# A change to a kernel

A Trainium2 kernel in Tile. Each change is traced through the code before it is run; then its result is given, and at the end why.

## The inputs

From the reference program:

~~~python
D_MODEL = 1024
BATCH = 1
SEQ = 256
DEPTH = 2
N_MIXERS = 2
N_CONV_LAYERS = (DEPTH + 1) // 2
N_ATTN_LAYERS = DEPTH // 2
D_FF = 2816
CONV_WIDTH = 31
N_HEADS = 16
HEAD_DIM = D_MODEL // N_HEADS
D_ATTN = N_HEADS * HEAD_DIM
BLOCK_Q = 128
RMS_EPS = 1e-6
LN_EPS = 1e-5
kernel_name = "macaron_conv_stickbreaking_hybrid"
_first_inputs = setup_inputs
_narrow_inputs = setup_inputs
_drawn_inputs = setup_inputs
def setup_inputs(seed: int = 0) -> dict:
    key = jax.random.key(seed)
    ks = jax.random.split(key, 16)
    f32 = jnp.float32
    nrm = lambda k, shape, scale: jax.random.normal(k, shape, f32) * scale
    return {
        "x": jax.random.normal(ks[0], (BATCH, SEQ, D_MODEL), f32),
        "norm_g": 1.0 + nrm(ks[1], (DEPTH, 3, D_MODEL), 0.01),
        "final_g": 1.0 + nrm(ks[2], (D_MODEL,), 0.01),
        "ffn_w_in": nrm(ks[3], (DEPTH, 2, D_MODEL, 2 * D_FF), D_MODEL ** -0.5),
        "ffn_w_out": nrm(ks[4], (DEPTH, 2, D_FF, D_MODEL), D_FF ** -0.5),
        "conv_w_pw1": nrm(ks[5], (N_CONV_LAYERS, D_MODEL, 2 * D_MODEL), D_MODEL ** -0.5),
        "conv_b_pw1": nrm(ks[6], (N_CONV_LAYERS, 2 * D_MODEL), 0.01),
        "conv_w_dw": nrm(ks[7], (N_CONV_LAYERS, CONV_WIDTH, D_MODEL), CONV_WIDTH ** -0.5),
        "conv_b_dw": nrm(ks[8], (N_CONV_LAYERS, D_MODEL), 0.01),
        "conv_ln_g": 1.0 + nrm(ks[9], (N_CONV_LAYERS, D_MODEL), 0.01),
        "conv_ln_b": nrm(ks[10], (N_CONV_LAYERS, D_MODEL), 0.01),
        "conv_w_pw2": nrm(ks[11], (N_CONV_LAYERS, D_MODEL, D_MODEL), D_MODEL ** -0.5),
        "conv_b_pw2": nrm(ks[12], (N_CONV_LAYERS, D_MODEL), 0.01),
        "attn_w_qkv": nrm(ks[13], (N_ATTN_LAYERS, D_MODEL, 3 * D_ATTN), D_MODEL ** -0.5),
        "attn_w_o": nrm(ks[14], (N_ATTN_LAYERS, D_ATTN, D_MODEL), D_ATTN ** -0.5),
    }
def setup_inputs(seed=0):
    import zlib
    import numpy as np
    out = dict(_first_inputs(seed))
    spreads = {}
    factors = {'norm_g': 4.982,
     'final_g': 31.096,
     'conv_b_pw1': 8.0,
     'conv_b_dw': 14.248,
     'conv_ln_g': 38.644,
     'conv_ln_b': 40.73,
     'conv_b_pw2': 28.108}
    for name, (base, spread) in spreads.items():
        noise = np.random.default_rng([zlib.crc32(name.encode()), seed]).standard_normal(out[name].shape)
        drawn = base * np.exp(spread * noise) if base else spread * noise
        out[name] = __import__('jax').numpy.asarray(drawn.astype(out[name].dtype))
    for name, factor in factors.items():
        out[name] = (out[name] * factor).astype(out[name].dtype)
    return out
def setup_inputs(seed=0):
    out = dict(_narrow_inputs(seed))
    wider = {'final_g': 6.31, 'conv_ln_g': 5.26, 'conv_ln_b': 5.12, 'conv_b_pw2': 5.22}
    for name, times in wider.items():
        mean = out[name].mean()
        out[name] = (mean + times * (out[name] - mean)).astype(out[name].dtype)
    return out
def setup_inputs(seed=0):
    import zlib
    import numpy as np
    out = dict(_drawn_inputs(seed))
    spreads = {}
    factors = {}
    for name, (base, spread) in spreads.items():
        noise = np.random.default_rng([zlib.crc32(name.encode()), seed]).standard_normal(out[name].shape)
        drawn = base * np.exp(spread * noise) if base else spread * noise
        out[name] = __import__('jax').numpy.asarray(drawn.astype(out[name].dtype))
    for name, factor in factors.items():
        out[name] = (out[name] * factor).astype(out[name].dtype)
    return out
~~~

## The kernel

This version passes the check below.

~~~python
from contextlib import ExitStack
import concourse.bass as bass
import concourse.tile as tile
from concourse import mybir
from concourse.masks import make_identity
from concourse._compat import with_exitstack
F32 = mybir.dt.float32
F32R = mybir.dt.float32r
BF16 = mybir.dt.bfloat16
AF = mybir.ActivationFunctionType
ALU = mybir.AluOpType
P = 128
D = 1024
KD = D // P
T = 2
DFF = 2816
NJ = DFF // 256
TAPS = 31
HEADS = 16
NPAIR = HEADS // 2
RMS_EPS = 1e-6
LN_EPS = 1e-5
NEG = -1.0e30
@with_exitstack
def trunk_kernel(
    ctx: ExitStack,
    tc: tile.TileContext,
    x, norm_g, final_g, ffn_w_in, ffn_w_out,
    conv_w_pw1, conv_b_pw1, conv_w_dw, conv_b_dw, conv_ln_g, conv_ln_b,
    conv_w_pw2, conv_b_pw2, attn_w_qkv, attn_w_o,
    out,
):
    nc = tc.nc
    const = ctx.enter_context(tc.tile_pool(name="const", bufs=1))
    rawp = ctx.enter_context(tc.tile_pool(name="rawp", bufs=2))
    ring = ctx.enter_context(tc.tile_pool(name="ring", bufs=6))
    acts = ctx.enter_context(tc.tile_pool(name="acts", bufs=1))
    wk = ctx.enter_context(tc.tile_pool(name="wk", bufs=2))
    ps_u = ctx.enter_context(tc.tile_pool(name="ps_u", bufs=2, space=bass.MemoryType.PSUM))
    ps_t = ctx.enter_context(tc.tile_pool(name="ps_t", bufs=2, space=bass.MemoryType.PSUM))
    ps_v = ctx.enter_context(tc.tile_pool(name="ps_v", bufs=1, space=bass.MemoryType.PSUM))
    xt = [acts.tile([P, D], F32, name=f"x{t}") for t in range(T)]
    xv = x[0].rearrange("(t p) d -> t p d", p=P)
    ov = out[0].rearrange("(t p) d -> t p d", p=P)
    for t in range(T):
        nc.sync.dma_start(xt[t], xv[t])
    ident = const.tile([P, P], F32, name="ident")
    make_identity(nc, ident)
    NV = 48 + 16 + 8 + 8 + 8
    vrow = const.tile([NV, P], F32, name="vrow")
    r0 = 0
    for src in (
        norm_g.rearrange("i j (k p) -> (i j k) p", p=P),
        conv_b_pw1.rearrange("i (k p) -> (i k) p", p=P),
        conv_b_dw.rearrange("i (k p) -> (i k) p", p=P),
        conv_ln_g.rearrange("i (k p) -> (i k) p", p=P),
        conv_ln_b.rearrange("i (k p) -> (i k) p", p=P),
    ):
        n = src.shape[0]
        nc.scalar.dma_start(vrow[r0 : r0 + n, :], src)
        r0 += n
    vec = const.tile([P, NV], F32, name="vec")
    pst = ps_t.tile([P, 512], F32, tag="tr", name="pst_vec")
    nc.tensor.transpose(pst[:, :NV], vrow, ident[:NV, :NV])
    nc.vector.tensor_copy(vec, pst[:, :NV])
    B1, BD, LG, LB = 48, 64, 72, 80
    wd = const.tile([P, KD, TAPS], F32, name="wd")
    def load_conv_taps():
        wrow = wk.tile([TAPS, D], F32, tag="sc4", name="wrow")
        nc.scalar.dma_start(wrow, conv_w_dw[0])
        ps = ps_t.tile([P, 512], F32, tag="tr", name="pst_wd")
        for k in range(KD):
            nc.tensor.transpose(
                ps[:, k * TAPS : (k + 1) * TAPS], wrow[:, k * P : (k + 1) * P], ident[:TAPS, :TAPS]
            )
        nc.vector.tensor_copy(wd.rearrange("p k t -> p (k t)"), ps[:, : KD * TAPS])
    half = const.tile([P, 1], F32, name="half")
    nc.gpsimd.memset(half, -0.5)
    fg = const.tile([P, D], F32, name="fg")
    maskn = const.tile([P, P], BF16, name="maskn")
    identb = const.tile([P, P], BF16, name="identb")
    uid = [0]
    def nm(s):
        uid[0] += 1
        return f"{s}_{uid[0]}"
    def split(hi, lo, src):
        nc.scalar.copy(hi, src)
        nc.vector.tensor_tensor(lo, src, hi.bitcast(F32), op=ALU.subtract)
    def load_w(src, shape):
        raw = rawp.tile([P, *shape], F32, tag="raw", name=nm("raw"))
        for dst_fn, s in src:
            nc.sync.dma_start(dst_fn(raw), s)
        hi = ring.tile([P, *shape], F32R, tag="hi", name=nm("hi"))
        lo = ring.tile([P, *shape], F32R, tag="lo", name=nm("lo"))
        split(hi, lo, raw)
        return hi, lo
    def load_pairs(w, c0, c1, n):
        wv = w.rearrange("(k p) n -> p k n", p=P)
        units = []
        for h in range(2):
            ks = slice(4 * h, 4 * h + 4)
            units.append(
                load_w(
                    [
                        (lambda r: r[:, :, 0, :], wv[:, ks, c0 : c0 + n]),
                        (lambda r: r[:, :, 1, :], wv[:, ks, c1 : c1 + n]),
                    ],
                    [4, 2, n],
                )
            )
        return units
    def load_rows(w, k0):
        wv = w.rearrange("(k p) n -> p k n", p=P)
        return load_w([(lambda r: r, wv[:, k0 : k0 + 2, :])], [2, D])
    def mm3(ps, lh, ll, rh, rl, start, stop):
        nc.tensor.matmul(ps, lh, rh, start=start, stop=False)
        nc.tensor.matmul(ps, lh, rl, start=False, stop=False)
        nc.tensor.matmul(ps, ll, rh, start=False, stop=stop)
    def rstd_of(ssum, scale, eps, name):
        v = wk.tile([P, 1], F32, tag="v1", bufs=4, name=nm("var"))
        nc.gpsimd.tensor_scalar(v, ssum, scale, eps, op0=ALU.mult, op1=ALU.add)
        r = wk.tile([P, 1], F32, tag=name, bufs=2, name=nm(name))
        nc.gpsimd.tensor_tensor(r, v, half, op=ALU.pow)
        return r
    def rms_stats(t):
        sq = wk.tile([P, D], F32, tag="sc4", name=nm("sq"))
        ss = wk.tile([P, 1], F32, tag="ss", bufs=4, name=nm("ss"))
        nc.scalar.activation(sq, xt[t], AF.Square, accum_out=ss)
        return rstd_of(ss, 1.0 / D, RMS_EPS, f"rstd{t}")
    def boundary(t, gi):
        h = acts.tile([P, KD, P], F32R, tag=f"hT{t}", name=nm("hT"))
        l = acts.tile([P, KD, P], F32R, tag=f"lT{t}", name=nm("lT"))
        for q in range(2):
            ps = ps_t.tile([P, 4, P], F32, tag="tr", name=nm("ptr"))
            for i in range(4):
                k = 4 * q + i
                nc.tensor.transpose(ps[:, i, :], xt[t][:, k * P : (k + 1) * P], ident)
            for i in range(4):
                k = 4 * q + i
                g = vec[:, gi * 8 + k : gi * 8 + k + 1]
                nc.scalar.activation(h[:, k, :], ps[:, i, :], AF.Copy, scale=g)
                nc.vector.scalar_tensor_tensor(
                    l[:, k, :], ps[:, i, :], g, h[:, k, :].bitcast(F32), op0=ALU.mult, op1=ALU.subtract
                )
        return h, l, rms_stats(t)
    def u_mm(t, hT, units, n):
        ps = ps_u.tile([P, 512], F32, tag="u", name=nm("psu"))
        h, l, _ = hT
        for k in range(KD):
            wh, wl = units[k // 4]
            mm3(ps[:, :n], h[:, k, :], l[:, k, :], wh[:, k % 4], wl[:, k % 4], k == 0, k == KD - 1)
        return ps
    def ffn(i, f, gi, hTs, next_gi, final=False):
        w_in, w_out = ffn_w_in[i, f], ffn_w_out[i, f]
        pv = [
            [ps_v.tile([P, 512], F32, tag=f"v{t}{n}", name=nm("psv")) for n in range(2)]
            for t in range(T)
        ]
        aT = {}
        def U(t, j, units):
            rstd = hTs[t][2]
            ps = u_mm(t, hTs[t], units, 512)
            s = wk.tile([P, 256], F32, tag="A", bufs=10, name=nm("s"))
            nc.scalar.activation(s, ps[:, 0:256], AF.Sigmoid, scale=rstd)
            p = wk.tile([P, 256], F32, tag="A", bufs=10, name=nm("p"))
            nc.vector.scalar_tensor_tensor(p, ps[:, 0:256], rstd, s, op0=ALU.mult, op1=ALU.mult)
            a = wk.tile([P, 256], F32, tag="A", bufs=10, name=nm("a"))
            nc.vector.scalar_tensor_tensor(a, ps[:, 256:512], rstd, p, op0=ALU.mult, op1=ALU.mult)
            pt = ps_t.tile([P, 2, P], F32, tag="tr", name=nm("ptr"))
            for q in range(2):
                nc.tensor.transpose(pt[:, q, :], a[:, q * P : (q + 1) * P], ident)
            ah = wk.tile([P, 2, P], F32R, tag="H", bufs=4, name=nm("ah"))
            al = wk.tile([P, 2, P], F32R, tag="L", bufs=4, name=nm("al"))
            split(ah, al, pt)
            aT[t, j] = (ah, al)
        def V(t, j, unit):
            ah, al = aT.pop((t, j))
            wh, wl = unit
            for q in range(2):
                for n in range(2):
                    ns = slice(n * 512, (n + 1) * 512)
                    mm3(
                        pv[t][n], ah[:, q, :], al[:, q, :], wh[:, q, ns], wl[:, q, ns],
                        j == 0 and q == 0, j == NJ - 1 and q == 1,
                    )
        def end(t):
            for n in range(2):
                ns = slice(n * 512, (n + 1) * 512)
                nc.vector.scalar_tensor_tensor(
                    xt[t][:, ns], pv[t][n], 0.5, xt[t][:, ns], op0=ALU.mult, op1=ALU.add
                )
            if final:
                rstd = rms_stats(t)
                o = wk.tile([P, D], F32, tag="sc4", name=nm("o"))
                nc.vector.scalar_tensor_tensor(o, xt[t], rstd, fg, op0=ALU.mult, op1=ALU.mult)
                nc.sync.dma_start(ov[t], o)
                return None
            return boundary(t, next_gi)
        outs = [None, None]
        prev = None
        for j in range(NJ):
            units = load_pairs(w_in, 256 * j, DFF + 256 * j, 256)
            vu = load_rows(w_out, 2 * j)
            U(0, j, units)
            if j < NJ - 1:
                U(1, j, units)
                if prev is not None:
                    V(0, j - 1, prev)
                    V(1, j - 1, prev)
            else:
                V(0, j - 1, prev)
                U(1, j, units)
                V(0, j, vu)
                outs[0] = end(0)
                V(1, j - 1, prev)
                V(1, j, vu)
                outs[1] = end(1)
            prev = vu
        return outs
    def conv(hTs, next_gi):
        load_conv_taps()
        PADW = TAPS - 1 + T * P
        up = acts.tile([P, KD, PADW], F32, tag="bigA", name="u_pad")
        acc = acts.tile([P, KD, T * P], F32, tag="bigB", name="acc")
        nc.gpsimd.memset(up[:, :, : TAPS - 1], 0.0)
        b2 = wk.tile([P, D], F32, tag="sc4", name="b2")
        nc.sync.dma_start(b2, conv_b_pw2[0:1, :].broadcast_to([P, D]))
        for t in range(T):
            nc.gpsimd.tensor_tensor(xt[t], xt[t], b2, op=ALU.add)
        def U(t, j, units):
            ps = u_mm(t, hTs[t], units, 512)
            vg = wk.tile([P, 512], F32, tag="B", bufs=4, name=nm("vg"))
            nc.scalar.activation(vg, ps, AF.Copy, scale=hTs[t][2])
            pt = ps_t.tile([P, 4, P], F32, tag="tr", name=nm("ptr"))
            for q in range(4):
                nc.tensor.transpose(pt[:, q, :], vg[:, q * P : (q + 1) * P], ident)
            for q in range(2):
                k = 2 * j + q
                s = wk.tile([P, P], F32, tag="sg", name=nm("sg"))
                nc.scalar.activation(s, pt[:, 2 + q, :], AF.Sigmoid, bias=vec[:, B1 + 8 + k : B1 + 9 + k])
                nc.vector.scalar_tensor_tensor(
                    up[:, k, TAPS - 1 + t * P : TAPS - 1 + (t + 1) * P],
                    pt[:, q, :], vec[:, B1 + k : B1 + k + 1], s, op0=ALU.add, op1=ALU.mult,
                )
        for j in range(4):
            units = load_pairs(conv_w_pw1[0], 256 * j, D + 256 * j, 256)
            for t in range(T):
                U(t, j, units)
            for q in range(2):
                k = 2 * j + q
                nc.vector.tensor_scalar(
                    acc[:, k, :], up[:, k, 0 : T * P], wd[:, k, 0:1], vec[:, BD + k : BD + k + 1],
                    op0=ALU.mult, op1=ALU.add,
                )
                for tau in range(1, TAPS):
                    nc.vector.scalar_tensor_tensor(
                        acc[:, k, :], up[:, k, tau : tau + T * P], wd[:, k, tau : tau + 1], acc[:, k, :],
                        op0=ALU.mult, op1=ALU.add,
                    )
        vunits = [load_rows(conv_w_pw2[0], 2 * q) for q in range(4)]
        outs = []
        for t in range(T):
            ts = slice(t * P, (t + 1) * P)
            st = wk.tile([P, 2, 6], F32, tag="st", name=nm("st"))
            pls = []
            for q in range(2):
                pl = ps_v.tile([P, 4, P], F32, tag=f"v{t}{q}", name=nm("pl"))
                for i in range(4):
                    nc.tensor.transpose(pl[:, i, :], acc[:, 4 * q + i, ts], ident)
                nc.vector.bn_stats(st[:, q, :], pl.rearrange("p k c -> p (k c)"))
                pls.append(pl)
            mv = wk.tile([P, 2], F32, tag="mv", name=nm("mv"))
            nc.vector.bn_aggr(mv, st.rearrange("p a b -> p (a b)"))
            rstd = rstd_of(mv[:, 1:2], 1.0, LN_EPS, "lnr")
            nmr = wk.tile([P, 1], F32, tag="nmr", name=nm("nmr"))
            nc.vector.scalar_tensor_tensor(nmr, mv[:, 0:1], -1.0, rstd, op0=ALU.mult, op1=ALU.mult)
            y = wk.tile([P, D], F32, tag="sc4", name=nm("y"))
            for q in range(2):
                nc.scalar.activation(
                    y[:, q * 512 : (q + 1) * 512], pls[q].rearrange("p k c -> p (k c)"), AF.Identity,
                    bias=nmr, scale=rstd,
                )
            fh = acts.tile([P, KD, P], F32R, tag=f"hT{t}", name=nm("fh"))
            fl = acts.tile([P, KD, P], F32R, tag=f"lT{t}", name=nm("fl"))
            for q in range(2):
                pt = ps_t.tile([P, 4, P], F32, tag="tr", name=nm("ptr"))
                z = wk.tile([P, 4, P], F32, tag="B", bufs=4, name=nm("z"))
                s = wk.tile([P, 4, P], F32, tag="B", bufs=4, name=nm("sgz"))
                for i in range(4):
                    k = 4 * q + i
                    nc.tensor.transpose(pt[:, i, :], y[:, k * P : (k + 1) * P], ident)
                for i in range(4):
                    k = 4 * q + i
                    lg, lb = vec[:, LG + k : LG + k + 1], vec[:, LB + k : LB + k + 1]
                    nc.scalar.activation(s[:, i, :], pt[:, i, :], AF.Sigmoid, bias=lb, scale=lg)
                    nc.vector.tensor_scalar(z[:, i, :], pt[:, i, :], lg, lb, op0=ALU.mult, op1=ALU.add)
                m = wk.tile([P, 4, P], F32, tag="B", bufs=4, name=nm("m"))
                nc.vector.tensor_tensor(m, z, s, op=ALU.mult)
                split(fh[:, 4 * q : 4 * q + 4, :], fl[:, 4 * q : 4 * q + 4, :], m)
            for n in range(2):
                ns = slice(n * 512, (n + 1) * 512)
                pv = ps_v.tile([P, 512], F32, tag=f"v{t}{n}", name=nm("psv"))
                for k in range(KD):
                    wh, wl = vunits[k // 2]
                    mm3(pv, fh[:, k, :], fl[:, k, :], wh[:, k % 2, ns], wl[:, k % 2, ns], k == 0, k == KD - 1)
                nc.vector.tensor_tensor(xt[t][:, ns], pv, xt[t][:, ns], op=ALU.add)
            outs.append(boundary(t, next_gi))
        return outs
    def attention(hTs, next_gi):
        scale = 1.0 / 8.0
        wv = attn_w_qkv[0].rearrange("(k p) (c n) -> p k c n", p=P, c=3)
        nc.gpsimd.memset(maskn, 0.0)
        nc.gpsimd.affine_select(
            out=maskn, in_=maskn, compare_op=ALU.is_gt, fill=NEG, base=0, pattern=[[-1, P]], channel_multiplier=1
        )
        make_identity(nc, identb)
        W0, W1 = P + 1, 2 * P + 1
        WS = W0 + W1
        ones = const.tile([P, WS], F32, name="ones")
        nc.gpsimd.memset(ones, 0.0)
        nc.gpsimd.memset(ones[:, P : P + 1], 1.0)
        nc.gpsimd.memset(ones[:, WS - 1 : WS], 1.0)
        nbs = []
        for i in range(2):
            nb = acts.tile([P, WS], F32, name=f"nb{i}")
            nc.gpsimd.memset(nb, 0.0)
            nbs.append(nb)
        pv = [
            [ps_v.tile([P, 512], F32, tag=f"v{t}{n}", name=nm("psv")) for n in range(2)]
            for t in range(T)
        ]
        oTs = []
        for p in range(NPAIR):
            units = []
            for h in range(2):
                ks = slice(4 * h, 4 * h + 4)
                srcs = []
                for c in range(3):
                    srcs.append((lambda r, c=c: r[:, :, c, :], wv[:, ks, c, p * P : (p + 1) * P]))
                units.append(load_w(srcs, [4, 3, P]))
            qT = wk.tile([P, T, P], F32, tag="A", bufs=10, name=nm("qT"))
            kT = wk.tile([P, T, P], F32, tag="A", bufs=10, name=nm("kT"))
            vs = []
            for t in range(T):
                ps = u_mm(t, hTs[t], units, 3 * P)
                qkv = wk.tile([P, 3 * P], F32, tag="A", bufs=10, name=nm("qkv"))
                nc.scalar.activation(qkv, ps[:, : 3 * P], AF.Copy, scale=hTs[t][2])
                pt = ps_t.tile([P, 2, P], F32, tag="tr", name=nm("ptr"))
                nc.tensor.transpose(pt[:, 0, :], qkv[:, 0:P], ident)
                nc.tensor.transpose(pt[:, 1, :], qkv[:, P : 2 * P], ident)
                nc.scalar.copy(qT[:, t, :], pt[:, 0, :])
                nc.scalar.copy(kT[:, t, :], pt[:, 1, :])
                vs.append(qkv[:, 2 * P :])
            po = ps_t.tile([P, T, P], F32, tag="tr", name=nm("po"))
            for e in range(2):
                es = slice(64 * e, 64 * e + 64)
                pz = ps_u.tile([P, 3, P], F32, tag="u", name=nm("pz"))
                nc.tensor.matmul(pz[:, 0, :], qT[es, 0, :], kT[es, 0, :], start=True, stop=False)
                nc.tensor.matmul(pz[:, 0, :], identb, maskn, start=False, stop=True)
                nc.tensor.matmul(pz[:, 1:3, :], qT[es, 1, :], kT[es, :, :], start=True, stop=False)
                nc.tensor.matmul(pz[:, 2, :], identb, maskn, start=False, stop=True)
                nb = nbs[e]
                be = wk.tile([P, 3, P], F32, tag="A", bufs=10, name=nm("be"))
                nc.scalar.activation(nb[:, 0:P], pz[:, 0, :], AF.Sigmoid, scale=-scale)
                nc.scalar.activation(
                    nb[:, W0 : W0 + 2 * P], pz[:, 1:3, :].rearrange("p a b -> p (a b)"), AF.Sigmoid, scale=-scale
                )
                nc.scalar.activation(be, pz, AF.Sigmoid, scale=scale)
                sc = wk.tile([P, WS], F32, tag="A", bufs=10, name=nm("scan"))
                nc.vector.tensor_tensor_scan(
                    sc[:, ::-1], nb[:, ::-1], ones[:, ::-1], 1.0, op0=ALU.mult, op1=ALU.add
                )
                a = wk.tile([P, 3, P], F32, tag="A", bufs=10, name=nm("aa"))
                nc.vector.tensor_tensor(a[:, 0, :], be[:, 0, :], sc[:, 1 : P + 1], op=ALU.mult)
                nc.vector.tensor_tensor(
                    a[:, 1:3, :].rearrange("p a b -> p (a b)"), be[:, 1:3, :].rearrange("p a b -> p (a b)"),
                    sc[:, W0 + 1 :], op=ALU.mult,
                )
                pa = ps_t.tile([P, 3, P], F32, tag="tr", name=nm("pa"))
                aT = wk.tile([P, 3, P], F32, tag="A", bufs=10, name=nm("aT"))
                for c in range(3):
                    nc.tensor.transpose(pa[:, c, :], a[:, c, :], ident)
                nc.vector.tensor_copy(aT, pa)
                nc.tensor.matmul(po[es, :, :], vs[0][:, es], aT[:, 0:2, :], start=True, stop=False)
                nc.tensor.matmul(po[es, 1, :], vs[1][:, es], aT[:, 2, :], start=False, stop=True)
            oh = wk.tile([P, T, P], F32R, tag="H", bufs=4, name=nm("oh"))
            ol = wk.tile([P, T, P], F32R, tag="L", bufs=4, name=nm("ol"))
            split(oh, ol, po)
            oTs.append((oh, ol))
            if p % 2 == 0:
                continue
            vu = load_rows(attn_w_o[0], p - 1)
            for t in range(T):
                for q in range(2):
                    oh, ol = oTs[p - 1 + q]
                    for n in range(2):
                        ns = slice(n * 512, (n + 1) * 512)
                        mm3(
                            pv[t][n], oh[:, t, :], ol[:, t, :], vu[0][:, q, ns], vu[1][:, q, ns],
                            p == 1 and q == 0, p == NPAIR - 1 and q == 1,
                        )
        outs = []
        for t in range(T):
            for n in range(2):
                ns = slice(n * 512, (n + 1) * 512)
                nc.vector.tensor_tensor(xt[t][:, ns], pv[t][n], xt[t][:, ns], op=ALU.add)
            outs.append(boundary(t, next_gi))
        return outs
    hTs = [boundary(t, 0) for t in range(T)]
    hTs = ffn(0, 0, 0, hTs, 1)
    hTs = conv(hTs, 2)
    hTs = ffn(0, 1, 2, hTs, 3)
    hTs = ffn(1, 0, 3, hTs, 4)
    hTs = attention(hTs, 5)
    nc.sync.dma_start(fg, final_g.rearrange("(o d) -> o d", o=1).broadcast_to([P, D]))
    ffn(1, 1, 5, hTs, None, final=True)
_INS = [
    "x", "norm_g", "final_g", "ffn_w_in", "ffn_w_out", "conv_w_pw1", "conv_b_pw1", "conv_w_dw", "conv_b_dw",
    "conv_ln_g", "conv_ln_b", "conv_w_pw2", "conv_b_pw2", "attn_w_qkv", "attn_w_o",
]
def kernel(**inputs):
    import numpy as np
    import concourse.bacc as bacc
    from concourse.bass_utils import run_bass_kernel_spmd
    nc = bacc.Bacc("TRN2", target_bir_lowering=False, num_devices=1)
    arrays, args = {}, []
    for name in _INS:
        a = np.ascontiguousarray(inputs[name])
        arrays[f"in_{name}_dram"] = a
        args.append(
            nc.dram_tensor(f"in_{name}_dram", a.shape, mybir.dt.from_np(a.dtype), kind="ExternalInput").ap()
        )
    o = nc.dram_tensor("out_dram", (1, T * P, D), F32, kind="ExternalOutput").ap()
    with tile.TileContext(nc) as tc:
        trunk_kernel(tc, *args, o)
    r = run_bass_kernel_spmd(nc, [arrays], core_ids=[0])
    return r.results[0]["out_dram"]
~~~

## The check

Each version is built for the chip and then run in the instruction-level simulator with its race detector on. The run must end, and the outputs must be finite and agree with the reference within bounds. A version can fail by a data race, a semaphore race, a deadlock, NaN or inf, wrong values, a read of memory that it has not written, or a refusal by the build. The simulator fills memory that was never written with NaN and refuses most reads of bytes that still belong to an earlier tile. Tile gives a tile its slot at its first write; tiles of one tag take their slots in the order in which the code first writes them, while other ready work may be reordered; a deadlock over slots is found when the kernel is built. The race detector takes semaphore waits and drains, with what follows from them, as order. Queue order serves between TensorE's matmuls and transposes, except in the row-tile case below; on another engine it does not order a compute instruction's write after an earlier compute instruction's read, whatever the distance. It also counts as data races, when nothing orders them, two engines on one PSUM bank and 32-partition quadrant, reads included; two matmuls from different row tiles of one tiling mode into one bank and quadrant; and two Pool instructions in which different Q7 cores both read or both write the same 16 partitions, the cores being counted from each operand's start partition. A wait on an engine's compute instruction covers its earlier compute instructions. Most reads of SBUF or PSUM bytes last written under another tensor's name are refused, padding included.

## Change 1, to the kernel above

~~~diff
--- before.py
+++ after.py
@@ -16,6 +16,7 @@
 DFF = 2816
 NJ = DFF // 256
 TAPS = 31
+PEB = 3
 HEADS = 16
 NPAIR = HEADS // 2
 RMS_EPS = 1e-6
@@ -83,35 +84,32 @@
     def nm(s):
         uid[0] += 1
         return f"{s}_{uid[0]}"
-    def split(hi, lo, src):
+    def split(hi, lo, src, eng=None):
         nc.scalar.copy(hi, src)
-        nc.vector.tensor_tensor(lo, src, hi.bitcast(F32), op=ALU.subtract)
-    def load_w(src, shape):
+        (eng or nc.vector).tensor_tensor(lo, src, hi.bitcast(F32), op=ALU.subtract)
+    def load_w(src, shape, eng=None, dma_pieces=1, pieces=2):
         raw = rawp.tile([P, *shape], F32, tag="raw", name=nm("raw"))
-        for dst_fn, s in src:
-            nc.sync.dma_start(dst_fn(raw), s)
         hi = ring.tile([P, *shape], F32R, tag="hi", name=nm("hi"))
         lo = ring.tile([P, *shape], F32R, tag="lo", name=nm("lo"))
-        split(hi, lo, raw)
+        step = shape[0] // dma_pieces
+        for a in range(0, shape[0], step):
+            ks = slice(a, a + step)
+            for c, s in enumerate(src):
+                nc.sync.dma_start(raw[:, ks, c, :], s[:, ks, :])
+        step = shape[0] // max(pieces, dma_pieces)
+        for a in range(0, shape[0], step):
+            ks = slice(a, a + step)
+            split(hi[:, ks], lo[:, ks], raw[:, ks], eng)
         return hi, lo
-    def load_pairs(w, c0, c1, n):
+    def load_pairs(w, c0, c1, n, **kw):
         wv = w.rearrange("(k p) n -> p k n", p=P)
-        units = []
-        for h in range(2):
-            ks = slice(4 * h, 4 * h + 4)
-            units.append(
-                load_w(
-                    [
-                        (lambda r: r[:, :, 0, :], wv[:, ks, c0 : c0 + n]),
-                        (lambda r: r[:, :, 1, :], wv[:, ks, c1 : c1 + n]),
-                    ],
-                    [4, 2, n],
-                )
-            )
-        return units
-    def load_rows(w, k0):
+        return [
+            load_w([wv[:, 4 * h : 4 * h + 4, c : c + n] for c in (c0, c1)], [4, 2, n], **kw) for h in range(2)
+        ]
+    def load_rows(w, k0, **kw):
         wv = w.rearrange("(k p) n -> p k n", p=P)
-        return load_w([(lambda r: r, wv[:, k0 : k0 + 2, :])], [2, D])
+        hi, lo = load_w([wv[:, k0 : k0 + 2, :]], [2, 1, D], **kw)
+        return hi[:, :, 0, :], lo[:, :, 0, :]
     def mm3(ps, lh, ll, rh, rl, start, stop):
         nc.tensor.matmul(ps, lh, rh, start=start, stop=False)
         nc.tensor.matmul(ps, lh, rl, start=False, stop=False)
@@ -150,7 +148,7 @@
             wh, wl = units[k // 4]
             mm3(ps[:, :n], h[:, k, :], l[:, k, :], wh[:, k % 4], wl[:, k % 4], k == 0, k == KD - 1)
         return ps
-    def ffn(i, f, gi, hTs, next_gi, final=False):
+    def ffn(i, f, gi, hTs, next_gi, first=False, final=False):
         w_in, w_out = ffn_w_in[i, f], ffn_w_out[i, f]
         pv = [
             [ps_v.tile([P, 512], F32, tag=f"v{t}{n}", name=nm("psv")) for n in range(2)]
@@ -176,8 +174,11 @@
         def V(t, j, unit):
             ah, al = aT.pop((t, j))
             wh, wl = unit
-            for q in range(2):
-                for n in range(2):
+            order = [(0, 0), (0, 1), (1, 0), (1, 1)]
+            if j == NJ - 1:
+                order = [(0, 0), (1, 0), (0, 1), (1, 1)]
+            for q, n in order:
+                if 1:
                     ns = slice(n * 512, (n + 1) * 512)
                     mm3(
                         pv[t][n], ah[:, q, :], al[:, q, :], wh[:, q, ns], wl[:, q, ns],
@@ -199,7 +200,7 @@
         outs = [None, None]
         prev = None
         for j in range(NJ):
-            units = load_pairs(w_in, 256 * j, DFF + 256 * j, 256)
+            units = load_pairs(w_in, 256 * j, DFF + 256 * j, 256, dma_pieces=4 if first and j == 0 else 1)
             vu = load_rows(w_out, 2 * j)
             U(0, j, units)
             if j < NJ - 1:
@@ -209,9 +210,9 @@
                     V(1, j - 1, prev)
             else:
                 V(0, j - 1, prev)
-                U(1, j, units)
                 V(0, j, vu)
                 outs[0] = end(0)
+                U(1, j, units)
                 V(1, j - 1, prev)
                 V(1, j, vu)
                 outs[1] = end(1)
@@ -223,6 +224,11 @@
         up = acts.tile([P, KD, PADW], F32, tag="bigA", name="u_pad")
         acc = acts.tile([P, KD, T * P], F32, tag="bigB", name="acc")
         nc.gpsimd.memset(up[:, :, : TAPS - 1], 0.0)
+        uh = [wk.tile([P, PADW], F32R, tag="A", bufs=10, name=nm("uh")) for _ in range(PEB)]
+        ul = [wk.tile([P, PADW], F32R, tag="A", bufs=10, name=nm("ul")) for _ in range(PEB)]
+        wdh = const.tile([P, PEB, TAPS], F32R, name="wdh")
+        wdl = const.tile([P, PEB, TAPS], F32R, name="wdl")
+        split(wdh, wdl, wd[:, KD - PEB :, :])
         b2 = wk.tile([P, D], F32, tag="sc4", name="b2")
         nc.sync.dma_start(b2, conv_b_pw2[0:1, :].broadcast_to([P, D]))
         for t in range(T):
@@ -242,12 +248,16 @@
                     up[:, k, TAPS - 1 + t * P : TAPS - 1 + (t + 1) * P],
                     pt[:, q, :], vec[:, B1 + k : B1 + k + 1], s, op0=ALU.add, op1=ALU.mult,
                 )
+        NB = KD - PEB
         for j in range(4):
-            units = load_pairs(conv_w_pw1[0], 256 * j, D + 256 * j, 256)
+            units = load_pairs(conv_w_pw1[0], 256 * j, D + 256 * j, 256, eng=nc.gpsimd)
             for t in range(T):
                 U(t, j, units)
             for q in range(2):
                 k = 2 * j + q
+                if k >= NB:
+                    split(uh[k - NB], ul[k - NB], up[:, k, :], nc.gpsimd)
+                    continue
                 nc.vector.tensor_scalar(
                     acc[:, k, :], up[:, k, 0 : T * P], wd[:, k, 0:1], vec[:, BD + k : BD + k + 1],
                     op0=ALU.mult, op1=ALU.add,
@@ -257,7 +267,32 @@
                         acc[:, k, :], up[:, k, tau : tau + T * P], wd[:, k, tau : tau + 1], acc[:, k, :],
                         op0=ALU.mult, op1=ALU.add,
                     )
-        vunits = [load_rows(conv_w_pw2[0], 2 * q) for q in range(4)]
+        for b in range(PEB):
+            k = NB + b
+            pc = ps_u.tile([P, T * P], F32, tag="u", name=nm("pc"))
+            for tau0 in range(0, TAPS, 16):
+                n = min(16, TAPS - tau0)
+                dh = ring.tile([P, n, P], F32R, tag="hi", name=nm("dh"))
+                dl = ring.tile([P, n, P], F32R, tag="lo", name=nm("dl"))
+                for i in range(n):
+                    nc.scalar.activation(
+                        dh[:, i, :], ident, AF.Copy, scale=wdh[:, b, tau0 + i : tau0 + i + 1].bitcast(F32)
+                    )
+                for c in range(0, n, 8):
+                    m = min(8, n - c)
+                    nc.gpsimd.tensor_tensor(
+                        dl[:, c : c + m, :], ident.unsqueeze(1).broadcast_to([P, m, P]),
+                        wdl[:, b, tau0 + c : tau0 + c + m].bitcast(F32).unsqueeze(2).broadcast_to([P, m, P]),
+                        op=ALU.mult,
+                    )
+                for i in range(n):
+                    tau = tau0 + i
+                    mm3(
+                        pc, dh[:, i, :], dl[:, i, :], uh[b][:, tau : tau + T * P], ul[b][:, tau : tau + T * P],
+                        tau == 0, tau == TAPS - 1,
+                    )
+            nc.scalar.activation(acc[:, k, :], pc, AF.Identity, bias=vec[:, BD + k : BD + k + 1])
+        vunits = [load_rows(conv_w_pw2[0], 2 * q, eng=nc.gpsimd) for q in range(4)]
         outs = []
         for t in range(T):
             ts = slice(t * P, (t + 1) * P)
@@ -334,10 +369,7 @@
             units = []
             for h in range(2):
                 ks = slice(4 * h, 4 * h + 4)
-                srcs = []
-                for c in range(3):
-                    srcs.append((lambda r, c=c: r[:, :, c, :], wv[:, ks, c, p * P : (p + 1) * P]))
-                units.append(load_w(srcs, [4, 3, P]))
+                units.append(load_w([wv[:, ks, c, p * P : (p + 1) * P] for c in range(3)], [4, 3, P]))
             qT = wk.tile([P, T, P], F32, tag="A", bufs=10, name=nm("qT"))
             kT = wk.tile([P, T, P], F32, tag="A", bufs=10, name=nm("kT"))
             vs = []
@@ -407,7 +439,7 @@
             outs.append(boundary(t, next_gi))
         return outs
     hTs = [boundary(t, 0) for t in range(T)]
-    hTs = ffn(0, 0, 0, hTs, 1)
+    hTs = ffn(0, 0, 0, hTs, 1, first=True)
     hTs = conv(hTs, 2)
     hTs = ffn(0, 1, 2, hTs, 3)
     hTs = ffn(1, 0, 3, hTs, 4)
~~~

### Trace

1. The hunks, in order.
   - `PEB = 3` is a new constant.
   - `split` gains an engine argument for the subtract.
   - `load_w` issues its DMAs and splits in pieces along axis 1 of the raw tile. Its tags are still `raw`, `hi` and `lo`.
   - `load_pairs` and `load_rows` pass plain source APs. Rows become `[2, 1, D]` and are returned squeezed.
   - `ffn` gains `first`. `V` reorders (q, n) on the last j, on PSUM tags `v00` to `v11`.
   - The last `ffn` trip moves `U(1, j)` behind `end(0)`.
   - `conv` adds `uh`/`ul` (tag `A`), `wdh`/`wdl` (const), three channel blocks on TensorE through `pc` (tag `u`), and `dh`/`dl` (ring tags).
   - Attention uses the new `load_w`.

2. `load_w` pieces. For pairs the shape is [4, 2, 256].
   - With dma_pieces 1, step is 4, so c=0 and c=1 each fill `raw[:, 0:4, c, :]`. The splits then take rows 0:2 and 2:4.
   - With dma_pieces 4, step is 1 and max(2, 4)=4, so there are four splits of one row each.
   - Rows are [2, 1, 1024]: one DMA into `raw[:, 0:2, 0, :]`, then splits of rows 0:1 and 1:2.
   - Attention is [4, 3, 128]: three DMAs into c=0..2, with splits 0:2 and 2:4.
   - Every byte of raw, hi and lo that is read is written first under the same tile. `hi[:, :, 0, :]` is [P, 2, D], so `wh[:, q, ns]` still names 512 columns.

3. Does the subtract on Pool read PSUM? `eng=nc.gpsimd` is passed only for raw weights and for `up[:, k, :]`, all SBUF. The calls with PSUM sources, `split(ah, al, pt)` and `split(oh, ol, po)`, leave `eng` at None and so stay on Vector. All Pool operands start at partition 0, so core k meets the same 16 partitions in each instruction, and Tile places the semaphores with ACT.

4. `V` on the last trip. The order is (0,0), (1,0), (0,1), (1,1). Start needs j == 0, which belongs to the old order. Stop is q == 1, which is second for each n. Each `pv[t][n]` has its own bank, so no start clears another group's bits. Per-bank sums keep q order.

5. `end(0)` ahead of `U(1, 10)`. `end(0)` reads `pv[0]` after `V(0, 9)` and `V(0, 10)`, which is complete. `boundary(0)` then writes a new `hT0`/`lT0` with bufs 1, whose last old reader is `U(0, 10)`, already issued. `U(1, 10)` reads `hTs[1]`, the old `hT1`, still untouched. Could tag slots lock?
   - `tr` has two slots: boundary's two tiles are drained by ACT and Vector before the later `pt` needs one.
   - `H` holds at most `aT[1,9]`, `aT[0,10]` and `aT[1,10]` past `V(0, 9)`, under 4.
   - `rstd0` has 2 slots; the new one joins the old.
   - `units` and `vu` are three ring slots, with `prev` a fourth, of 6.

   No wait points backwards in this order.

6. The conv weights. `load_conv_taps()` fills all [P, 8, 31] of `wd` before `split(wdh, wdl, wd[:, 5:, :])`, shape [P, 3, 31]. The default engine is Vector, and the source is SBUF. Every entry is written before `dh` and `dl` read them.

7. The tag `A` tiles. `uh`/`ul` are made early but first written at k=5 (j=2, q=1), k=6 and k=7 (j=3). Six of 10 slots are taken, and nothing else in `conv` uses `A`. A row is 286*4 = 1144 bytes, below the existing 1544. `split` reads `up[:, k, 0:286]`: columns 0:30 come from the memset, 30:158 and 158:286 from `U(0, j)` and `U(1, j)`, both issued first. The widest tap read is 30:286, which fits exactly.

8. The diagonal products. For b=0, tau0=0, n=16: `dh` is 16*128*4 = 8192 bytes, the ring slot size. For tau0=16, n=15; Pool chunks are 8 and 7. `ident` broadcasts to [P, m, P], and `wdl[...]` along the last axis, giving diag(w_lo) for each tap. ACT writes `ident * wdh`; the scale is a [P, 1] pointer, as `boundary` already has with Copy. The stationary is diagonal, hence its own transpose, so the product is w[c]*u[c, tau+t], the Vector form. High-high, high-low and low-high are all summed.

9. `pc` accumulation. It is 256 fp32, 1 KiB, in one bank of `u`. Start falls at tau 0 only, stop at tau 30, across two ring tiles. No other start enters that bank while the group is open, since live tiles never share one. The Trainium skill's PSUM page says start clears bits only and a later matmul adds where the bit is set, so 31 taps add up. ACT writes `acc[:, k, :]` with the bias for k = 5, 6, 7; Vector wrote k = 0..4. All eight blocks are filled before the transposes.

10. Does the ring stall? Per tag the order is eight `units`, six diagonals, then four `vunits`, on 6 slots. Each diagonal is released after its own 16 or 15 `mm3` calls, and needs only earlier tiles (`uh`, `wdh`, `ident`). The four `vunits` follow and stay for both t, while no conv load comes after them. `raw` is freed by its own splits. No cycle closes.

11. Space, per partition, rounded to 32 bytes.
    - const: 512+512+352+992+32+4096+256+256+1568+384+384 = 9344.
    - rawp: 16384. ring: 12*8192 = 98304.
    - acts: 8192+16384+9152+8192+3136 = 45056.
    - wk: 8192+15680+4096+4096+8192+1024 plus 704 of small tags = 41984.

    The sum is 211072 against 208 KiB = 212992, leaving 1920. Growth is 768, so the sum fits, though that limit is stated only as approximate. PSUM stays 2+2+4 = 8 banks.

12. Operand rules. Moving slices `uh[b][:, tau:...]` start on 4-byte multiples; odd taps such as 4 bytes in are element-aligned, as the SBUF page of the Trainium skill asks. The skill does not say whether an fp32r moving operand needs an even start. Writers of `uh`, `ul`, `dh` and `dl` all write F32R tiles.

13. Weighing. No certain fault emerged. The riskiest new access is the shifted read of `uh`/`ul`, closed by the memset of the pad and the full `split` of `up[:, k, :]`. Remaining risk lies in the builder's acceptance of the broadcasts and the narrow space margin. The forecast is that it will pass.

Verdict before the run: it passes the check (chance of passing: 83 in 100).

### Result

The version passed the check.

## Why change 1 passed

A near version was refused by the build:

~~~text
ValueError: Not enough space for pool "wk" with 47.75 kb per partition, max_allocated=0 in MemoryType.SB. There was 42.71875 kb per partition left
  Pool allocated at kernel.py:39
  line 467, in kernel: trunk_kernel(tc, *args, o)
~~~

From that version to this one:

~~~diff
--- before.py
+++ after.py
@@ -225,6 +225,6 @@
         acc = acts.tile([P, KD, T * P], F32, tag="bigB", name="acc")
         nc.gpsimd.memset(up[:, :, : TAPS - 1], 0.0)
-        uh = wk.tile([P, PEB, PADW], F32R, tag="uh", bufs=1, name="uh")
-        ul = wk.tile([P, PEB, PADW], F32R, tag="ul", bufs=1, name="ul")
+        uh = [wk.tile([P, PADW], F32R, tag="A", bufs=10, name=nm("uh")) for _ in range(PEB)]
+        ul = [wk.tile([P, PADW], F32R, tag="A", bufs=10, name=nm("ul")) for _ in range(PEB)]
         wdh = const.tile([P, PEB, TAPS], F32R, name="wdh")
         wdl = const.tile([P, PEB, TAPS], F32R, name="wdl")
@@ -257,5 +257,5 @@
                 k = 2 * j + q
                 if k >= NB:
-                    split(uh[:, k - NB, :], ul[:, k - NB, :], up[:, k, :], nc.gpsimd)
+                    split(uh[k - NB], ul[k - NB], up[:, k, :], nc.gpsimd)
                     continue
                 nc.vector.tensor_scalar(
@@ -289,5 +289,5 @@
                     tau = tau0 + i
                     mm3(
-                        pc, dh[:, i, :], dl[:, i, :], uh[:, b, tau : tau + T * P], ul[:, b, tau : tau + T * P],
+                        pc, dh[:, i, :], dl[:, i, :], uh[b][:, tau : tau + T * P], ul[b][:, tau : tau + T * P],
                         tau == 0, tau == TAPS - 1,
                     )
~~~

SBUF space is where this version could most easily have broken. These lines keep it right:

`uh = [wk.tile([P, PADW], F32R, tag="A", bufs=10, name=nm("uh")) for _ in range(PEB)]` and its `ul` twin.

The rule comes from the message: pool `wk` must fit in what the earlier pools leave. The near version gave `uh` and `ul` their own tags with `bufs=1`. Each was 3*286*4 = 3432 bytes, padded to 3456, so together 6912 bytes or 6.75 KiB. The message asks for 47.75 KiB where 42.71875 is left, which is 5.03125 too much. Without the two tags `wk` needs 41.0 KiB.

Tag `A` already reserves ten slots, each sized by the 386-column scan tile (1544 bytes, padded to 1568). A 286-column tile takes 1144 bytes, so six of them add nothing. The six slots are free because nothing else in `conv` uses `A`: `vg`, `z` and `m` use tag `B`. The FFN tiles before it have their last readers earlier in the code, and `uh`/`ul` are last read by the `pc` matmuls. The two new const tiles add 768 bytes, and the rest still fits.

The trace in hindsight. The forecast was right. Step 7 decided it with "below the existing 1544", and step 11 added up the bytes. Its `wk` figure, 41984, is exactly the message's 47.75 KiB less 6912.

Step 11 is false in "leaving 1920". The other pools recount to 169088, and the message leaves 43744 for `wk`, so the margin is 43744 - 41984 = 1760. The limit in force is 212832, 160 bytes under the 212992 assumed. The printed text does not explain the 160, and step 11 did call the limit approximate.

The pass settles the doubts of steps 12 and 13 for the builder and simulator: the broadcasts and the odd-tap moving operands were accepted. It settles nothing about fp32r starts on the chip.

To carry over. When a change adds working tiles to a nearly full SBUF, check whether they take a new tag or an existing one whose slots are at least as large, and whether that tag's slots are free over the new tiles' lifetime. Add the pools in bytes, and treat the roughly 208 KiB usable figure as approximate.
